# A change to a kernel

A Trainium2 kernel in Tile for eight cores. Each change is traced through the code before it is run; then its result is given, and at the end why.

## The inputs

From the reference program:

~~~python
D_MODEL = 1024
BATCH = 1
SEQ = 512
DEPTH = 2
DEC_BATCH = 1
DEC_SEQ = 512
PAST_LEN = 128
HEAD_DIM = 64
GRID_W = 64
NA_HEADS = 4
NA_WIN_H = 8
NA_WIN_W = 16
SW_HEADS = 4
SW_KV_HEADS = 2
SW_HALF_WINDOW = 128
SW_BLOCK = 128
DIL_PAIRS = ((128, 1), (512, 4), (2048, 16))
DIL_HEADS_PER_GROUP = 2
DIL_HEADS = DIL_HEADS_PER_GROUP * len(DIL_PAIRS)
DIFF_HEADS = 4
DIFF_HALF = HEAD_DIM // 2
DIFF_Q_BLOCK = 128
T5_BUCKETS = 32
T5_MAX_DIST = 128
T5_B0 = 0
T5_C0 = T5_B0 + SW_HEADS
T5_D0 = T5_C0 + DIL_HEADS
T5_HEADS = T5_D0 + DIFF_HEADS
A_W = 3 * NA_HEADS * HEAD_DIM
B_W = (SW_HEADS + 2 * SW_KV_HEADS) * HEAD_DIM
C_W = 3 * DIL_HEADS * HEAD_DIM
D_W = 3 * DIFF_HEADS * HEAD_DIM
PROJ_WIDTH = A_W + B_W + C_W + D_W
SPLIT_POINTS = (A_W, A_W + B_W, A_W + B_W + C_W)
MIX_WIDTH = (NA_HEADS + SW_HEADS + DIL_HEADS + DIFF_HEADS) * HEAD_DIM
D_FF = 2816
RMS_EPS = 1e-6
NEG_INF = -1e30
kernel_name = 'hybrid_parallel_heads_bidir_encoder'
_drawn_inputs = setup_float32
def setup_float32(seed: int = 0) -> dict:
    key = jax.random.key(0)
    ks = jax.random.split(key, 24)
    D = D_MODEL
    def nrm(k, shape, scale):
        return jax.random.normal(k, shape, jnp.float32) * scale
    return {
        'x_prompt': nrm(ks[0], (BATCH, SEQ, D), 1.0),
        'x_sample': nrm(ks[1], (DEC_BATCH, DEC_SEQ, D), 1.0),
        'c_prompt': nrm(ks[2], (BATCH, D), 1.0),
        'c_sample': nrm(ks[3], (DEC_BATCH, D), 1.0),
        'norm_attn_g': 1.0 + nrm(ks[4], (DEPTH, D), 0.05),
        'norm_ffn_g': 1.0 + nrm(ks[5], (DEPTH, D), 0.05),
        'w_ada': nrm(ks[6], (DEPTH, D, 6 * D), 0.5 * D ** -0.5),
        'b_ada': nrm(ks[7], (DEPTH, 6 * D), 0.02),
        'w_in': nrm(ks[8], (DEPTH, D, PROJ_WIDTH), D ** -0.5),
        'qkn_a': 1.0 + nrm(ks[9], (DEPTH, 2, HEAD_DIM), 0.05),
        'qkn_b': 1.0 + nrm(ks[10], (DEPTH, 2, HEAD_DIM), 0.05),
        'qkn_c': 1.0 + nrm(ks[11], (DEPTH, 2, HEAD_DIM), 0.05),
        'qkn_d': 1.0 + nrm(ks[12], (DEPTH, 2, DIFF_HALF), 0.05),
        'rpb_a': nrm(ks[13], (DEPTH, NA_HEADS, 2 * NA_WIN_H - 1, 2 * NA_WIN_W - 1), 0.1),
        'sink_b': nrm(ks[14], (DEPTH, SW_HEADS), 0.5),
        't5_table': nrm(ks[15], (T5_BUCKETS, T5_HEADS), 0.1),
        'lam_d': nrm(ks[16], (DEPTH, 4, DIFF_HALF), 0.1),
        'subln_d': 1.0 + nrm(ks[17], (DEPTH, HEAD_DIM), 0.05),
        'w_out': nrm(ks[18], (DEPTH, MIX_WIDTH, D), MIX_WIDTH ** -0.5),
        'w_up': nrm(ks[19], (DEPTH, D, 2 * D_FF), D ** -0.5),
        'conv_w': nrm(ks[20], (DEPTH, 3, 2 * D_FF), 0.3) + jnp.array([0.0, 1.0, 0.0], jnp.float32)[None, :, None],
        'conv_b': nrm(ks[21], (DEPTH, 2 * D_FF), 0.02),
        'w_down': nrm(ks[22], (DEPTH, D_FF, D), D_FF ** -0.5),
    }
def setup_float32(seed=0):
    import zlib
    import numpy as np
    out = dict(_drawn_inputs(seed))
    spreads = {}
    factors = {'norm_attn_g': 8.0,
     'qkn_a': 8.0,
     'qkn_b': 8.0,
     'qkn_c': 8.0,
     'qkn_d': 8.0,
     'rpb_a': 8.0,
     'sink_b': 8.0,
     't5_table': 8.0,
     'lam_d': 8.0,
     'subln_d': 7.085,
     'conv_b': 6.144}
    for name, (base, spread) in spreads.items():
        noise = np.random.default_rng([zlib.crc32(name.encode()), seed]).standard_normal(out[name].shape)
        drawn = base * np.exp(spread * noise) if base else spread * noise
        out[name] = __import__('jax').numpy.asarray(drawn.astype(out[name].dtype))
    for name, factor in factors.items():
        out[name] = (out[name] * factor).astype(out[name].dtype)
    return out
def setup_inputs():
    return {k: jnp.asarray(v).astype(jnp.bfloat16) for k, v in setup_float32(0).items()}
~~~

## The kernel

This version passes the check below. Parts that the changes do not touch are left out, as marked.

~~~python
import math
import numpy as np
import ml_dtypes
from concourse import bass, mybir
from concourse.libnrt import PhysicalAddress, logical_to_physical_core_id
from concourse.replica_groups import get_dma_mask_from_physical
F32 = mybir.dt.float32
F16 = mybir.dt.float16
I32 = mybir.dt.int32
BF = mybir.dt.bfloat16
ACT = mybir.ActivationFunctionType
ALU = mybir.AluOpType
AX = mybir.AxisListType
NARM = 512
NEG = -1e30
EPS = 1e-6
T5_THRESH = (1, 2, 3, 4, 5, 6, 7, 8, 12, 16, 23, 32, 46, 64, 91)
def input_shard_spec():
    return {}
def t5_bucket(rel):
    n = abs(int(rel))
    b = sum(1 for t in T5_THRESH if n >= t)
    return b + (16 if rel > 0 else 0)
# ... lines 24 to 95 left out
def send(cc, sem, src, slot):
    for arm in cc.tc.SwitchCoreId([mybir.EngineType.Pool], n=NARM):
        j, rt = routes(arm)
        cc.remote_dma_fused([
            bass.RemoteDMATransfer(
                dma_engine_mask=m, srcs=[src(jj)],
                dsts=[bass.Dst(slot(j), rid=pa.rid, pnc=pa.pnc, write_sem=sem.sem)])
            for jj, pa, m in rt])
def collective(tc, outs, sems):
    return tc.collective(replica_groups=[list(range(8))], alternate_barrier_sems=True, shared_outs=outs, sems=sems)
def kernel(tc, ins, outs):
# ... lines 107 to 113 left out
    V, S, G, T = nc.vector, nc.scalar, nc.gpsimd, nc.tensor
    cn = consts_np()
    dr = {k: nc.inline_tensor(np.ascontiguousarray(v), name="k_" + k) for k, v in cn.items()}
    with contextlib.ExitStack() as st:
        sb = st.enter_context(tc.sbuf_pool(name="sb", bufs=1))
# ... lines 119 to 125 left out
        def mmt():
            return pmm.tile([128, 512], F32, name="mm")
        def ipt():
            return pip.tile([128, 512], F32, name="ip")
        crow = sb.tile([16, 128], BF, name="crow")
        for s, nm in enumerate(("c_prompt", "c_sample")):
            sy.dma_start(out=crow[8 * s:8 * s + 8, :], in_=ins[nm][0, :].rearrange("(k p) -> k p", p=128))
        ident = sb.tile([128, 128], F32, name="ident")
        S.dma_start(out=ident[:], in_=dr["ident"][:, :])
        grow = sb.tile([32, 128], BF, name="grow")
        S.dma_start(out=grow[0:16, :], in_=ins["norm_attn_g"][:, :].rearrange("l (k p) -> (l k) p", p=128))
        S.dma_start(out=grow[16:32, :], in_=ins["norm_ffn_g"][:, :].rearrange("l (k p) -> (l k) p", p=128))
        bada = sb.tile([1, 2, 768], BF, name="mr")
        wada = [None, None]
        def gated(bi, on):
            if on is not None:
                tc.add_manual_dep(bi.ins, on.ins.name, mybir.DependencyInfo(mybir.DependencyClass.Sync, mybir.DependencyReason.DATA),
                                  reason="the load stays behind the exchange")
        def load_ada(l, on=None):
            wada[l] = sb.tile([128, 8, 768], BF, name="wd")
            for hf in range(2):
                gated(sy.dma_start(out=wada[l][:, 4 * hf:4 * hf + 4, :],
                                   in_=ins["w_ada"][l, 512 * hf:512 * hf + 512, bass.ds(pid * 768, 768)].rearrange("(k p) n -> p k n", p=128)), on)
        xin = sb.tile([128, 2, 1024], BF, name="xn")
        for s, nm in enumerate(("x_prompt", "x_sample")):
            sy.dma_start(out=xin[:, s, :], in_=ins[nm][0, bass.ds(j * 128, 128), :].rearrange("(i c) d -> c i d", c=4))
        flag = sb.tile([128, 2], F32, name="flag")
        sy.dma_start(out=flag[:], in_=dr["flag"][bass.ds(pid, 1), :].broadcast_to([128, 2]))
        hsel = sb.tile([16, 640], BF, name="usAB")
# ... lines 155 to 157 left out
        selc = sb.tile([32, 8], F32, name="selc")
        sy.dma_start(out=selc[:], in_=dr["sel"][bass.ds(pid * 32, 32), :])
        wout = sb.tile([128, 9, 1024], BF, name="wout")
        W = {}
        HEADS = ((j * 64, 256), None, (2432 + j * 64, 256), (1280 + hh * 64, 384), (1408 + hh * 64, 384), (1536 + hh * 64, 384))
        def win_part(l, slots, on=None):
            for (t, h) in slots:
                if h == 1:
                    off = 768 + (j * 64 if t == 0 else 256 + 128 * (t - 1) + kv * 64)
                else:
                    off = HEADS[h][0] + HEADS[h][1] * t
                gated(sy.dma_start(out=W["in"][:, :, 6 * t + h, :],
                                   in_=ins["w_in"][l, :, bass.ds(off, 64)].rearrange("(k p) n -> p k n", p=128)), on)
        def new_win():
            W["in"] = sb.tile([128, 8, 18, 64], BF, name="win")
        def load_wout(l, on=None):
            w = ins["w_out"]
            for h, c0, c1, r in ((0, 0, 3, 0), (1, 0, 3, 256), (0, 1, 4, 896), (1, 1, 4, 512), (0, 2, 5, 640), (1, 2, 5, 768),
                                 (0, 6, 7, 128), (1, 6, 7, 384)):
                gated(sy.dma_start(out=wout[64 * h:64 * h + 64, c0:c1 + 1:c1 - c0, :],
                                   in_=w[l, r:r + 128, :].rearrange("(a p) n -> p a n", p=64)), on)
            gated(sy.dma_start(out=wout[:, 8, :], in_=w[l, 1024:1152, :]), on)
        def load_wup(l, on=None):
            w = ins["w_up"]
            wup = W["up"] = sb.tile([128, 8, 2, 640], BF, name="wup")
            wupm = W["upm"] = sb.tile([128, 8, 2, 64], BF, name="wupm")
            for h in range(2):
                gated(sy.dma_start(out=wup[:, :, h, :],
                                   in_=w[l, :, bass.ds(2816 * h + j * 704, 640)].rearrange("(k p) n -> p k n", p=128)), on)
            for h in range(2):
                gated(sy.dma_start(out=wupm[:, :, h, :],
                                   in_=w[l, :, bass.ds(2816 * h + j * 704 + 640, 64)].rearrange("(k p) n -> p k n", p=128)), on)
        def load_wd(l, on=None):
            w = ins["w_down"]
            wd = W["d"] = sb.tile([128, 6, 1024], BF, name="wd")
            gated(sy.dma_start(out=wd[:, 0:5, :], in_=w[l, bass.ds(704 * j, 640), :].rearrange("(c p) n -> p c n", p=128)), on)
            gated(sy.dma_start(out=wd[0:64, 5, :], in_=w[l, bass.ds(704 * j + 640, 64), :]), on)
        new_win()
        win_part(0, [(0, 2), (0, 3), (1, 2), (1, 3)] + [(2, h) for h in range(6)])
        oh = sb.tile([34, 1024], BF, name="uc")
        tT = sb.tile([16, 34], BF, name="tT")
# ... lines 199 to 202 left out
        ohc = sb.tile([34, 256], BF, name="ohc")
        S.dma_start(out=ohc[:], in_=dr["ohc"][:, :])
        s0 = sb.tile([128, 3, 3], F16, name="s0")
        b0 = sb.tile([38, 3, 2, 128], F16, name="b0")
        qrow = sb.tile([2, 2, 3, 128], BF, name="usD")
        amask = sb.tile([128, 64], BF, name="amask")
        lamr = sb.tile([128, 2, 4, 32], BF, name="lamr")
        sinkr = sb.tile([128, 2], BF, name="sinkr")
        subr = sb.tile([128, 2, 64], BF, name="subr")
        def load_small():
# ... lines 213 to 221 left out
            sy.dma_start(out=subr[:].rearrange("p a b -> p (a b)"),
                         in_=ins["subln_d"][:, :].rearrange("(o a) b -> o (a b)", o=1).broadcast_to([128, 128]))
            sy.dma_start(out=amask[:], in_=dr["amask"][:, :])
        load_small()
        scra = nc.dram_tensor("scr_a", (2, 128 * 1920), BF)
        biasA = sb.tile([128, 14, 64], BF, name="biasA")
        rpbt = sb.tile([128, 15, 31], BF, name="rr")
        def load_rpb(l):
            sy.dma_start(out=rpbt[:].rearrange("p a b -> p (a b)"),
                         in_=ins["rpb_a"][l, bass.ds(j, 1), :, :].rearrange("o a b -> o (a b)").broadcast_to([128, 465]))
        def build_bias_a(l):
            rr = rpbt
            rp = sb.tile([128, 15, 128], BF, name="rp")
            G.memset(rp[:], 0.0)
            G.tensor_copy(rp[0:64, 0:14, 112:128], rr[0:64, 1:15, 0:16])
            G.tensor_copy(rp[0:64, 1:15, 0:15], rr[0:64, 1:15, 16:31])
            G.tensor_copy(rp[64:128, 0:14, 48:79], rr[64:128, 0:14, :])
            sy.dma_start(out=scra[l, :].rearrange("(p f) -> p f", p=128), in_=rp[:].rearrange("p a b -> p (a b)"))
            for c in range(4):
                o = scra[l, 127 + 1919 * c:128 + 1919 * c]
                sy.dma_start(out=biasA[32 * c:32 * c + 32, :, :],
                             in_=bass.AP(tensor=o.tensor, offset=o.offset, ap=[[4 * 1919, 32], [128, 14], [1, 64]]))
        def mask_bias_a():
            G.tensor_tensor(biasA[:], biasA[:], amask[:].unsqueeze(1).broadcast_to([128, 14, 64]), ALU.add)
        wz = wk4.tile([128, 512], F16, name="P")
        V.memset(wz[:], 0.0)
        def warm(n, src, lhs):
            p = ipt()
            for _ in range(n):
                T.matmul(p[:], lhsT=lhs, rhs=src, start=True, stop=True)
        warm(5, wz[:], wz[:, 0:128])
        ident16 = sb.tile([128, 128], F16, name="ident16")
        V.tensor_copy(ident16[:], ident[:])
        one4 = sb.tile([1, 4], F16, name="one4")
        V.memset(one4[:, 0:2], 1.0)
        V.memset(one4[:, 2:4], 0.0)
        def colform(rows, n):
            r32 = wk.tile([n, 128], F32, name="cf%d" % n)
            V.tensor_copy(r32[:], rows)
            p = mmt()
            T.transpose(p[:, 0:n], r32[:], ident[0:n, 0:n])
            return p
        def rsqrt(y, m, shape, tag, eng=None):
            E = eng or V
            t = wk.tile(shape, F32, name="nt" + tag)
# ... lines 267 to 277 left out
        cp = colform(crow[:], 16)
        warm(10, wz[:], wz[:, 0:128])
        ct = sb.tile([128, 16], F32, name="ct")
        V.tensor_copy(ct[:], cp[:, 0:16])
        ce = sb.tile([128, 16], F32, name="ce")
# ... lines 283 to 286 left out
        sl = sb.tile([128, 8, 4], F16, name="sl")
# ... lines 288 to 290 left out
        gcol = sb.tile([128, 32], F32, name="gcol")
        p = colform(grow[:], 32)
        V.tensor_copy(gcol[:], p[:, 0:32])
        warm(12, wz[:], wz[:, 0:128])
        x = sb.tile([128, 1024], F32, name="x")
        def build_x():
            for hf in range(2):
                cs = slice(512 * hf, 512 * hf + 512)
                S.activation(x[:, cs], xin[:, 0, cs], ACT.Copy, scale=flag[:, 0:1])
                V.scalar_tensor_tensor(x[:, cs], xin[:, 1, cs], flag[:, 1:2], x[:, cs], ALU.mult, ALU.add)
        mall = [None, None]
        modc = [sb.tile([128, 4, 8], F32, name="modc%d" % l) for l in range(2)]
        gates = [[None, None], [None, None]]
        def ada(l):
            msb = sb.tile([4, 768], F32, name="hs")
# ... lines 306 to 309 left out
            for c0, cw, p in halves:
                T.matmul(p[0:4, 0:cw], lhsT=one4[:], rhs=bada[:, l, c0:c0 + cw], start=False, stop=True)
            S.copy(msb[:, 0:384], halves[0][2][0:4, 0:384])
            S.copy(msb[:, 384:768], halves[1][2][0:4, 0:384])
            ma = mall[l] = sb.tile([32, 768], F32, name="mall%d" % l)
            with collective(tc, [ma[:]], 1) as cc:
                (recv,) = cc.sems
                cc.remote_dma_broadcast_einops(ma[:], msb[:], remote_sem=recv, repeat="R p f -> S (R p) f")
                cc.wait_inc(recv, 16, acquire=[ma[:]])
        def build_mod(l):
            ma = mall[l]
            p = mmt()
            for o in range(6):
                T.matmul(p[:, 8 * o:8 * o + 8], lhsT=ma[:, 128 * o:128 * o + 128], rhs=selc[:], start=True, stop=True)
            pc = wk.tile([128, 8, 6], F32, name="pc")
            V.tensor_copy(pc[:], p[:, 0:48].rearrange("p (o r) -> p r o", o=6))
            pf = pc[:].rearrange("p r o -> p (r o)")
            for i, m in enumerate((0, 1, 3, 4)):
                if i % 2 == 0:
                    V.tensor_copy(modc[l][:, i, :], pf[:, 8 * m:8 * m + 8])
                else:
                    n = i // 2
                    V.scalar_tensor_tensor(modc[l][:, i, :], pf[:, 8 * m:8 * m + 8], 1.0,
                                           gcol[:, 16 * n + 8 * l:16 * n + 8 * l + 8], ALU.add, ALU.mult)
        def build_gates(l, which=((0, 2), (1, 5))):
            ma = mall[l]
            for n, m in which:
                g = sb.tile([128, 1024], F16, name="gate%d" % n)
                c = 0
                while c < 1024:
                    r, o = divmod(1024 * m + c, 768)
                    w = min(768 - o, 1024 - c, 512)
                    p = mmt()
                    T.matmul(p[:, 0:w], lhsT=selc[:, r:r + 1].broadcast_to([32, 128]), rhs=ma[:, o:o + w], start=True, stop=True)
                    S.copy(g[:, c:c + w], p[:, 0:w])
                    c += w
                gates[l][n] = g
        qcol = sb.tile([128, 3, 2], F32, name="qcol")
        nlam = sb.tile([128, 2], F32, name="nlam")
        subg = sb.tile([128, 2, 64], F32, name="subg")
        sink = sb.tile([128, 2], F32, name="sink")
        nsink = sb.tile([128, 2], F32, name="nsink")
        def setup_q():
            qpr = sb.tile([2, 3, 128], F32, name="usAB")
            V.tensor_tensor(qpr[:], qrow[:, 0], qrow[:, 1], ALU.mult)
            V.tensor_scalar(qpr[:], qpr[:], 0.125, None, ALU.mult)
            V.tensor_scalar(qpr[:, 2, 0:64], qpr[:, 2, 0:64], 8.0 / math.sqrt(32.0), None, ALU.mult)
            return qpr
        def setup_qcol(qpr):
            p = mmt()
            for t in range(3):
                T.transpose(p[:, 2 * t:2 * t + 2], qpr[:, t, :], ident[0:2, 0:2])
            V.tensor_copy(qcol[:].rearrange("p a b -> p (a b)"), p[:, 0:6])
        def setup_rest():
            lt = sb.tile([128, 2, 2, 32], F32, name="lt")
            lv = lamr[:].rearrange("p l (a b) e -> p l a b e", b=2)
            V.tensor_tensor(lt[:], lv[:, :, :, 0, :], lv[:, :, :, 1, :], ALU.mult)
            ls = sb.tile([128, 2, 2], F32, name="ls")
            V.tensor_reduce(ls[:], lt[:], AX.X, ALU.add)
            S.activation(ls[:], ls[:], ACT.Exp)
            V.tensor_tensor(nlam[:], ls[:, :, 1], ls[:, :, 0], ALU.subtract)
            for l in range(2):
                li = 0.8 - 0.6 * math.exp(-0.3 * l)
                V.tensor_scalar(nlam[:, l:l + 1], nlam[:, l:l + 1], -li, None, ALU.add)
                V.tensor_scalar(subg[:, l, :], subr[:, l, :], 1.0 - li, None, ALU.mult)
            V.tensor_copy(sink[:], sinkr[:])
            V.tensor_scalar(nsink[:], sink[:], -1.0, None, ALU.mult)
        bias = {}
        scr = nc.dram_tensor("scr_t5", (5, 128 * 1024), BF)
        t5b = sb.tile([34, 5, 128], BF, name="usC0")
        def bias_heads():
            for c0, w in ((0, 512), (512, 128)):
                p = ipt()
                T.matmul(p[0:34, 0:w], lhsT=tT[:], rhs=hsel[:, c0:c0 + w], start=True, stop=True)
                S.copy(t5b[:].rearrange("p a b -> p (a b)")[:, c0:c0 + w], p[0:34, 0:w])
        bvec = {}
        BT = ("B", "C0", "D", "C1", "C2")
        def bias_rows(i):
            cls = i >= 3
            if i != 4:
                bvec["v"] = sb.tile([128, 512 if cls else 1024], BF, name=("ms1", "mt", "mr1", "ms2")[i])
            o0 = 256 if i == 4 else 0
            vec = bvec[i] = bvec["v"]
            for hf in range(1 if cls else 2):
                p = ipt()
                w = 256 if cls else 512
                T.matmul(p[:, 0:w], lhsT=t5b[:, i, :], rhs=(ohc if cls else oh)[:, w * hf:w * hf + w], start=True, stop=True)
                (V.tensor_copy if (i + hf) % 2 else S.copy)(vec[:, o0 + w * hf:o0 + w * hf + w], p[:, 0:w])
        def bias_write(i, on):
            if i >= 3:
                o0 = 256 * (i - 3)
                gated(sy.dma_start(out=scr[i, 0:128 * 256].rearrange("(p f) -> p f", p=128), in_=bvec[i][:, o0:o0 + 256]), on)
            else:
                gated(sy.dma_start(out=scr[i, :].rearrange("(p f) -> p f", p=128), in_=bvec[i][:]), on)
        for i in range(5):
            bias[BT[i]] = sb.tile([128, 128 if i >= 3 else 896], BF, name="bias" + BT[i])
        def bias_read(i):
            bt = bias[BT[i]]
            if i >= 3:
                sy.dma_start(out=bt[:], in_=scr[i, 127:127 + 128 * 255].rearrange("(p f) -> p f", p=128)[:, 0:128])
            else:
                o = scr[i, 127:128]
                sy.dma_start(out=bt[:], in_=bass.AP(tensor=o.tensor, offset=o.offset, ap=[[1023, 4], [4 * 1023, 32], [1, 896]]))
        ccol = [None, None]
        def load_conv(l):
            cr = sb.tile([44, 128], BF, name="cr")
            for h in range(2):
                o = 2816 * h + j * 704
                sy.dma_start(out=cr[20 * h:20 * h + 15, :],
                             in_=ins["conv_w"][l, :, bass.ds(o, 640)].rearrange("a (c p) -> a c p", p=128))
                sy.dma_start(out=cr[20 * h + 15:20 * h + 20, :],
                             in_=ins["conv_b"][l, bass.ds(o, 640)].rearrange("(c p) -> c p", p=128))
                sy.dma_start(out=cr[40:43, 64 * h:64 * h + 64], in_=ins["conv_w"][l, :, bass.ds(o + 640, 64)])
                sy.dma_start(out=cr[43:44, 64 * h:64 * h + 64],
                             in_=ins["conv_b"][l:l + 1, bass.ds(o + 640, 64)])
            return cr
        def build_conv(l, cr):
            p = colform(cr[:], 44)
            cc_ = sb.tile([128, 44], F32, name="ccol%d" % l)
            V.tensor_copy(cc_[:], p[:, 0:44])
            V.tensor_scalar(cc_[:, 20:40], cc_[:, 20:40], 0.5, None, ALU.mult)
            V.tensor_scalar(cc_[64:128, 40:44], cc_[64:128, 40:44], 0.5, None, ALU.mult)
            ccol[l] = cc_
        ssq = sb.tile([128, 2], F32, name="ssq")
        def square(hf):
            sq = sb.tile([128, 512], BF, name="sqj")
            S.activation(sq[:], x[:, 512 * hf:512 * hf + 512], ACT.Square, scale=1.0 / 32, accum_out=ssq[:, hf:hf + 1])
        def norm_scale():
            m = wk.tile([128, 1], F32, name="nm")
            V.scalar_tensor_tensor(m[:], ssq[:, 0:1], EPS, ssq[:, 1:2], ALU.add, ALU.add)
            r = wk.tile([128, 1], F32, name="nr")
            rsqrt(r[:], m[:], [128, 1], "1")
            xn = sb.tile([128, 1024], F32, name="xn")
            for hf in range(2):
                V.tensor_scalar(xn[:, 512 * hf:512 * hf + 512], x[:, 512 * hf:512 * hf + 512], r[:], None, ALU.mult)
            return xn
        def norm_turn(xn):
            ps = [mmt(), mmt()]
            for hf in range(2):
                for q in range(4):
                    k = 4 * hf + q
                    o = 256 * hf + 128 * (q % 2)
                    T.transpose(ps[q // 2][:, o:o + 128], xn[:, 128 * k:128 * k + 128], ident[:])
            return ps
# ... lines 454 to 466 left out
        vsb = sb.tile([128, 4, 4, 64], F16, name="vsb")
        vcl = sb.tile([128, 4, 128], F16, name="vcl")
        PEv, ACTv, DVEv = mybir.EngineType.PE, mybir.EngineType.Activation, mybir.EngineType.DVE
        ACC = {}
        qm = [sb.tile([128, 24], F32, name="qm%d" % i) for i in range(2)]
        qy = [sb.tile([128, 24], F32, name="qy%d" % i) for i in range(2)]
        qyr = [sb.tile([128, 4, 38], F16, name="qyr%d" % i) for i in range(2)]
# ... lines 474 to 476 left out
        def stat(n, w=4):
            if n not in ACC:
                ACC[n] = sb.tile([128, w], F32, name="st_" + n)
            return ACC[n]
# ... lines 481 to 485 left out
        ada(0)
        warm(4, wz[:], wz[:, 0:128])
        ps0 = norm_turn(xn0)
        bias_heads()
        bias_rows(2)
        build_mod(0)
        cr = None
        for l in range(2):
            hs = sb.tile([128, 2, 8, 128], F16, name="hs")
            hr = sb.tile([128, 2, 4, 8, 128], F16, name="hrcv")
            ht = sb.tile([128, 8, 128], F32, name="ht")
            if l:
                xn = norm_scale()
                warm(8, rs[1][:, 3, :], ident16[:])
                ps = norm_turn(xn)
            else:
                ps = ps0
            with collective(tc, [hr[:, 0], hr[:, 1]], 3) as cc:
                for hf in range(2):
                    ks = slice(4 * hf, 4 * hf + 4)
                    modulate(l, 0, ps, hs[:, 0], (hf,))
                    send(cc, cc.sems[hf], lambda jj: hs[:, 0, ks], lambda r: hr[:, 0, r, ks])
                modulate(l, 0, ps, ht)
                for hf in range(2):
                    V.tensor_tensor(hs[:, 1, 4 * hf:4 * hf + 4, :], ht[:, 4 * hf:4 * hf + 4, :],
                                    hs[:, 0, 4 * hf:4 * hf + 4, :], ALU.subtract)
                send(cc, cc.sems[2], lambda jj: hs[:, 1], lambda r: hr[:, 1, r])
                for hf in range(2):
                    cc.wait_inc(cc.sems[hf], 16, acquire=[hr[:, 0, :, 4 * hf:4 * hf + 4]])
                cc.wait_inc(cc.sems[2], 16, acquire=[hr[:, 1]])
            if l == 0:
                qpr = setup_q()
                setup_rest()
            warm(5, hs[:, 0, 0:4, :], ident16[:])
            vraw = sb.tile([128, 4, 128], F16, name="vraw")
            gate0 = [None]
            def vproj(r):
                p = mmt()
                for k in range(8):
                    T.matmul(p[:, 0:384], lhsT=hr[:, 0, r, k, :], rhs=W["in"][:, k, 12:18, :], start=(k == 0), stop=(k == 7))
                S.copy(vsb[:, r, :, :], p[:, 0:256].rearrange("p (a b) -> p a b", b=64))
                S.copy(vraw[:, r, :], p[:, 256:384])
            def vperm():
                p = mmt()
                for c in range(4):
                    for r in range(4):
                        T.matmul(p[32 * r:32 * r + 32, 128 * c:128 * c + 128], lhsT=ident16[:, c:128:4], rhs=vraw[:, r, :],
                                 start=True, stop=True)
                V.tensor_copy(vcl[:].rearrange("p a b -> p (a b)"), p[:])
            qkh = sb.tile([128, 6, 512], F16, name="g16")
            qkl = sb.tile([128, 6, 512], F16, name="gr")
            acc = {}
            raw = {}
            def proj_items(t):
                def piece(z, hf, k0):
                    def f():
# ... lines 542 to 549 left out
                        if hf == 1 and k0 == 4:
                            sq = wk.tile([128, 512], F16, name="sqk%d" % z)
                            S.activation(sq[:], acc[z][:], ACT.Square, scale=0.125)
                            pr = wk.tile([128, 512], F32, name="praw%d" % z)
# ... lines 554 to 557 left out
            def norm_items(t):
# ... lines 559 to 561 left out
                def f1():
                    pm = mmt()
                    for z in range(2):
                        for r in range(4):
                            T.matmul(pm[:, 6 * r + 3 * z:6 * r + 3 * z + n], lhsT=raw[(t, z)][0][:, 128 * r:128 * r + 128],
                                     rhs=s0[:, t, 0:n], start=True, stop=True)
                    mv = m[:].rearrange("p (a b) -> p a b", b=3)
                    pv = pm[:, 0:24].rearrange("p (a b) -> p a b", b=3)
                    V.tensor_scalar(mv[:, :, 0:n], pv[:, :, 0:n], EPS, None, ALU.add)
                    E = V if t == 2 else G
# ... lines 572 to 575 left out
                def f2():
                    pt = mmt()
                    pv = pt[:].bitcast(F16)
                    for r in range(4):
                        T.transpose(pv[0:38, 128 * r:128 * r + 128], yr[:, r, :], ident16[:])
                    rr = wk.tile([38, 512], F16, name="rrow")
                    V.tensor_copy(rr[:], pv[0:38, 0:512])
                    box["rr"] = rr
                def views(z):
                    a = raw[(t, z)][1][:]
                    if t == 1:
                        return (lambda h: h.rearrange("p (c u) -> p c u", c=4)), a.rearrange("p (u c) -> p c u", c=4)
                    if z == 0:
                        return (lambda h: h.rearrange("p (b c i) -> p b c i", b=4, c=4)), a.rearrange("p (b i c) -> p b c i", b=4, c=4)
                    return (lambda h: h), a
                def f3():
                    for z in range(2):
                        pb = mmt()
                        T.matmul(pb[:], lhsT=b0[:, t, z, :], rhs=box["rr"][:], start=True, stop=True)
                        pr = raw[(t, z)][1]
                        V.tensor_tensor(pr[:], pr[:], pb[:], ALU.mult)
                        drip()
                        view, src = views(z)
                        S.copy(view(qkh[:, 2 * t + z, :]), src)
                def f4():
                    for z in range(2):
                        view, src = views(z)
                        V.tensor_tensor(view(qkl[:, 2 * t + z, :]), src, view(qkh[:, 2 * t + z, :]), ALU.subtract)
                        drip()
                return [f1, f2, f3, f4]
            micro = []
            def drip(n=2):
                for _ in range(n):
                    if micro:
                        micro.pop(0)()
            ms1 = sb.tile([128, 4, 256], F16, name="ms1")
            ms2 = sb.tile([128, 4, 128], F16, name="ms2")
# ... lines 613 to 619 left out
            NEGS = {"D0": lambda b: junk[:, b:b + 1], "D1": lambda b: junk[:, 4 + b:5 + b], "A": lambda b: junk[:, b:b + 1],
                    "B": lambda b: nB[:, b:b + 1], "C0": lambda b: n3[:, b, 0, 0:1]}
            DENS = {"D0": lambda b: dD[:, 0, b:b + 1], "D1": lambda b: dD[:, 1, b:b + 1], "A": lambda b: dAB[:, b, 0:1],
                    "B": lambda b: dAB[:, b, 1:2], "C0": lambda b: n3[:, b, 0, 1:2]}
            cur = {}
            def score(ps):
                for i in range(3):
                    for (p, a0, a1, tt, q0, kk, ww) in ps:
                        qa = (qkl if i == 1 else qkh)[a0:a1, 2 * tt, q0:q0 + 128]
                        ka = (qkl if i == 2 else qkh)[a0:a1, 2 * tt + 1, kk:kk + ww]
                        T.matmul(p, lhsT=qa, rhs=ka, start=(i == 0), stop=(i == 2))
            scr4 = sb.tile([128, 4, 512], F32, name="rr_")
            turn = [0]
            def probs(p, bi, init, ng, ds_, P):
                turn[0] += 1
                sc = scr4[:, turn[0] % 4, 0:P.shape[1]]
                V.tensor_tensor_reduce(sc, p, bi, -1.0, init, ALU.add, ALU.min, ng)
                S.activation(P, sc, ACT.Exp, bias=ng, scale=-1.0, accum_out=ds_)
                drip()
            def dense_step(maps, ui, last, early=None):
                box = {}
                def f_s():
                    ps = []
                    for (nm, r0, r1, t, b, lo_, hi_, bi, init, u) in maps:
                        w = 128 * (hi_ - lo_)
                        ps.append((mmt()[:, 0:w], r0, r1, t, 128 * b, 128 * lo_, w))
                    score(ps)
                    box["P"] = []
                    for (p, *_, w), (nm, r0, r1, t, b, lo_, hi_, bi, init, u) in zip(ps, maps):
                        P = wk4.tile([128, 512], F16, name="P")
                        probs(p, bi, init, NEGS[nm](b), DENS[nm](b), P[:, 0:w])
                        box["P"].append(P)
                def f_t():
                    pt = ppt.tile([128, 2, 512], F16, name="pt")
                    PT = box["PT"] = wk.tile([128, 2, 512], F16, name="PT")
# ... lines 655 to 666 left out
                def f_p():
                    if ui not in cur:
                        cur[ui] = pu.tile([128, 2, 4, 64], F32, name="u")
                    U = cur[ui]
# ... lines 671 to 677 left out
                    elif last:
                        us = cur["us" + ui] = sb.tile([128, 2, 4, 64], F32, name="us" + ui)
# ... lines 680 to 685 left out
            nd = sb.tile([128, 4, 2, 2], F32, name="nd")
            def class_step(last, mid):
                box = {}
                def f_s():
                    ps = [mmt(), mmt()]
                    box["P"] = Ps = [wk4.tile([128, 512], F16, name="P") for _ in range(2)]
                    for c in range(4):
                        cs = slice(128 * c, 128 * c + 128)
                        score([(ps[m][:, cs], 64 * m, 64 * m + 64, 1, 128 * c, 128 * c, 128) for m in range(2)])
                    mid()
                    for c in range(4):
                        cs = slice(128 * c, 128 * c + 128)
                        for m in range(2):
                            probs(ps[m][:, cs], bias["C%d" % (m + 1)][:], 1e30, nd[:, c, m, 0:1], nd[:, c, m, 1:2], Ps[m][:, cs])
                def f_t():
                    pt = ppt.tile([128, 2, 512], F16, name="pt")
                    PT = box["PT"] = wk.tile([128, 2, 512], F16, name="PT")
                    for m in range(2):
                        for c in range(4):
                            T.transpose(pt[:, m, 128 * c:128 * c + 128], box["P"][m][:, 128 * c:128 * c + 128], ident16[:])
                    V.tensor_copy(PT[:], pt[:])
                def f_p():
                    U = mmt()[:].rearrange("p (m b d) -> p m b d", m=2, b=4)
# ... lines 709 to 722 left out
            uc = sb.tile([128, 2, 4, 64], F32, name="uc")
            full = lambda b: (0, 4)
            band = lambda b: (max(0, b - 1), min(4, b + 2))
            def toep(nm, b, lo_, hi_):
                return bias[nm][:, 384 - 128 * b + 128 * lo_:384 - 128 * b + 128 * hi_]
            def early_d():
                rd = stat("rd", 8)
                micro.append(lambda: V.reciprocal(rd[:], stat("dD", 8)[:]))
                micro.append(lambda: V.tensor_scalar(rd[:, 4:8], rd[:, 4:8], nlam[:, l:l + 1], None, ALU.mult))
            def fin_d():
# ... lines 733 to 735 left out
                sD, rD = stat("sD"), stat("rD")
                G.tensor_tensor(us[:], us[:], rd[:].rearrange("p (m b) -> p m b", m=2).unsqueeze(3).broadcast_to([128, 2, 4, 64]), ALU.mult)
                G.tensor_tensor(us[:, 0], us[:, 0], us[:, 1], ALU.add)
                G.tensor_tensor(us[:, 1], us[:, 0], us[:, 0], ALU.mult)
                def rest():
                    V.tensor_reduce(sD[:], us[:, 1], AX.X, ALU.add)
                    G.tensor_tensor(us[:, 0], us[:, 0], subg[:, l, :].unsqueeze(1).broadcast_to([128, 4, 64]), ALU.mult)
                    G.tensor_scalar(sD[:], sD[:], 1.0 / 64, EPS, ALU.mult, ALU.add)
                    rsqrt(rD[:], sD[:], [128, 4], "d", G)
                    G.tensor_tensor(ms1[:, :, 0:64], us[:, 0], rD[:].unsqueeze(2).broadcast_to([128, 4, 64]), ALU.mult)
                return rest
            def early_ab(b):
                S.activation(eB[:, b:b + 1], nB[:, b:b + 1], ACT.Exp, bias=sink[:, l:l + 1])
                micro.append(lambda: V.tensor_tensor(dAB[:, b, 1:2], eB[:, b:b + 1], dAB[:, b, 1:2], ALU.add))
                micro.append(lambda: V.reciprocal(rAB[:, b, :], dAB[:, b, :]))
            def fin_ab(b, U):
                micro.append(lambda: V.tensor_tensor(ms2[:, b, :].rearrange("p (m d) -> p m d", m=2), U[:, :, b, :],
                                                     rAB[:, b, :].unsqueeze(2).broadcast_to([128, 2, 64]), ALU.mult))
            def fin_c():
                us = cur["usC0"]
# ... lines 756 to 758 left out
                nC = lambda g: n3[:, :, g, 0]
                b3 = lambda a: a[:].unsqueeze(2).broadcast_to([128, 4, 3])
                micro.append(lambda: V.tensor_tensor(mn[:], nC(1), nC(2), ALU.min))
                micro.append(lambda: V.tensor_tensor(mn[:], mn[:], nC(0), ALU.min))
# ... lines 763 to 768 left out
                def out():
                    G.tensor_tensor(ms1[:, :, 64:128], us[:, 0], wg[:, :, 0].unsqueeze(2).broadcast_to([128, 4, 64]), ALU.mult)
                    for m in range(2):
                        G.tensor_tensor(ms1[:, :, 128 + 64 * m:192 + 64 * m], uc[:, m],
                                        wg[:, :, m + 1].unsqueeze(2).broadcast_to([128, 4, 64]), ALU.mult)
                    send(cc, cc.sems[0], lambda jj: ms1[:, jj, :], lambda r: mr1[:, r, :])
                micro.append(out)
# ... lines 776 to 781 left out
            for bb in (0, 2):
                steps.append(dense_step([
                    ("C0", 64, 128, 2, b, *band(b), toep("C0", b, *band(b)), 1e30, 0) for b in (bb, bb + 1)],
                    "C0", (lambda: None) if bb == 2 else None))
            steps.append(class_step(fin_c, lambda: (ny[1](), ny[2]())))
            for b in range(4):
                lo_, hi_ = band(b)
                steps.append(dense_step([
                    ("A", 0, 64, 0, b, 0, 4, biasA[:, 6 - 2 * b:14 - 2 * b, :].rearrange("p a b -> p (a b)"), 1e30, 0),
                    ("B", 64, 128, 0, b, lo_, hi_, toep("B", b, lo_, hi_), nsink[:, l:l + 1], 1)],
                    "AB", (lambda U, b=b: fin_ab(b, U)), (lambda b=b: early_ab(b))))
            px, pz, py = proj_items(2), proj_items(1), proj_items(0)
            nx, nz, ny = norm_items(2), norm_items(1), norm_items(0)
            mr1 = sb.tile([128, 4, 256], F16, name="mr1")
            mr2 = sb.tile([128, 4, 128], F16, name="mr2")
            for n, i in enumerate((0, 4, 1, 5, 2, 3, 6, 7)):
                px[i]()
                if l == 0 and n == 2:
                    setup_qcol(qpr)
            if l == 0:
                bias_write(2, gate0[0])
# ... lines 803 to 824 left out
            if l == 0:
                for i in (1, 3, 4, 0):
                    bias_write(i, None)
                for i in (1, 3, 4, 0):
                    bias_read(i)
                build_bias_a(0)
                load_wout(0, gate0[0])
                load_ada(1, gate0[0])
            load_wup(l, gate0[0])
            if l == 0:
                gf = [[lambda: build_gates(0, ((0, 2),))], [lambda: build_gates(0, ((1, 5),))]]
            else:
                gf = [[lambda: build_gates(1, ((1, 5),))], [lambda: build_conv(1, cr)]]
            fills = [[pz[3], pz[4], pz[5], mask_bias_a], [pz[6], pz[7], py[0], nz[0]], [py[1], py[2], py[3]],
                     [nz[1], py[4], py[5], py[6], nz[2]], [py[7], nz[3], ny[0]], [], [ny[3]], *gf]
            n = len(steps)
            with collective(tc, [mr1[:], mr2[:]], 2) as cc:
                for i in range(n + 2):
                    if i < n:
                        steps[i][0]()
                    if 0 <= i - 1 < n:
                        steps[i - 1][1]()
                    for f in (fills[i] if i < len(fills) else []):
                        f()
# ... lines 849 to 851 left out
                    if 5 <= i < n:
                        warm(3, qkh[:, 4, :], ident16[:])
                    for f in todo:
                        f()
# ... lines 856 to 859 left out
            if l == 0:
                cr = load_conv(0)
            mt = sb.tile([128, 9, 128], F16, name="mt")
            dd = sb.tile([128, 128], F16, name="dd")
# ... lines 864 to 866 left out
            def residual(p, n, hf):
                t = wk.tile([128, 512], F32, name="praw0")
                cs = slice(512 * hf, 512 * hf + 512)
                V.tensor_tensor(t[:], p[:], gates[l][n][:, cs], ALU.mult)
                (V if hf else G).tensor_tensor(x[:, cs], x[:, cs], t[:], ALU.add)
                square(hf)
            po = [mmt(), mmt()]
            for i, part in enumerate(parts):
# ... lines 875 to 877 left out
                for q, (src, c) in enumerate(part):
                    T.transpose(pv[:, 128 * q:128 * q + 128], src, ident16[:])
                V.tensor_copy(mt[:, o:o + len(part), :].rearrange("p a b -> p (a b)"), pv[:, 0:128 * len(part)])
                for hf in range(2):
# ... lines 882 to 886 left out
            hs2 = sb.tile([128, 8, 128], F16, name="hs")
            xn = norm_scale()
            warm(8, mt[:, 0:4, :], ident16[:])
            ps = norm_turn(xn)
            h2 = sb.tile([128, 4, 8, 128], F16, name="hrcv")
# ... lines 892 to 898 left out
            if l == 0:
                build_conv(0, cr)
                ada(1)
            else:
                prm = sb.tile([128, 128], F32, name="ms1")
                prm16 = sb.tile([128, 128], F16, name="ms2")
                for q in (prm, prm16):
                    V.tensor_copy(q[:].rearrange("p (i c) -> p c i", c=4), ident[:].rearrange("p (c i) -> p c i", c=4))
                warm(8, hs2[:, 0:4, :], ident16[:])
            load_wd(l, gate0[0])
            g16 = sb.tile([128, 4, 6, 128], F16, name="g16")
            up0 = [None]
            def up(lhs, ks=range(8), p=None):
                p = p or mmt()
                for k in ks:
                    g0 = T.matmul(p[:], lhsT=lhs(k), rhs=h2[:, :, k, :], start=(k == 0), stop=(k == 7))
                    up0[0] = up0[0] or g0
                return p
            def conv(p, cw, o):
                S.activation(o[:], p[:], ACT.Identity, bias=cw[3], scale=cw[1])
                V.scalar_tensor_tensor(o[:, 1:512], p[:, 0:511], cw[0], o[:, 1:512], ALU.mult, ALU.add)
                V.scalar_tensor_tensor(o[:, 0:511], p[:, 1:512], cw[2], o[:, 0:511], ALU.mult, ALU.add)
            def canon(a):
                return a.rearrange("p (b i c) -> p b c i", b=4, c=4)
            def flat(a):
                return a.rearrange("p (b c i) -> p b c i", b=4, c=4)
            def blk(a):
                return a.rearrange("p (b t) -> p b t", b=4)
# ... lines 927 to 930 left out
            def glu(c, act, fin):
                n = 128 if c < 5 else 64
                uv = wk.tile([128, 512], F32, name="praw0")
                ug = wk.tile([128, 512], F32, name="praw1")
# ... lines 935 to 950 left out
                def act2():
                    th = box["th"] = wk.tile([128, 512], F32, name="PT")
                    S.activation(flat(th[0:n, :]), canon(ug[0:n, :]), ACT.Tanh)
                    pr = box["pr"] = wk.tile([128, 512], F32, name="pr")
                    (V if c == 4 else G).tensor_tensor(flat(pr[0:n, :]), canon(uv[0:n, :]), canon(ug[0:n, :]), ALU.mult)
                def fin2():
                    V.scalar_tensor_tensor(g16[0:n, :, c, :], blk(box["th"][0:n, :]), 1.0, blk(box["pr"][0:n, :]), ALU.add, ALU.mult)
                return act2, fin2
            rs = [sb.tile([128, 4, 512], F16, name=n_) for n_ in ("hs", "xn")]
            rr_ = sb.tile([128, 2, 4, 512], F16, name="rr_")
            if l == 1:
                xb = sb.tile([128, 1024], BF, name="ht")
            def down(hf, b, p, cs):
                for c in cs:
                    kk = 128 if c < 5 else 64
                    T.matmul(p[:], lhsT=g16[0:kk, b, c, :], rhs=W["d"][0:kk, c, 512 * hf:512 * hf + 512],
                             start=(c == 5), stop=(c == 4))
            def shed(hf, b, p):
                if b % 2:
                    S.copy(rs[hf][:, b, :], p[:])
                else:
                    V.tensor_copy(rs[hf][:, b, :], p[:])
            if l == 1:
                xall = sb.tile([128, 2, 8, 512], BF, name="win")
                G.memset(xall[:].bitcast(F32), 0.0)
            with collective(tc, [rr_[:, 0], rr_[:, 1]] + ([xall[:, 0], xall[:, 1]] if l else []), 4 if l else 2) as cc:
                act, fin = glu(5, lambda: None, lambda: None)
                if l == 0:
                    cr = load_conv(1)
                    new_win()
                    load_rpb(1)
# ... lines 982 to 987 left out
                ps = [mmt() for _ in range(4)]
                for c in (5, 0, 1, 2, 3):
                    for b in range(4):
                        down(0, b, ps[b], (c,))
                fin()
                for b in range(4):
                    down(0, b, ps[b], (4,))
                    shed(0, b, ps[b])
                send(cc, cc.sems[0], lambda jj: rs[0][:, jj], lambda r: rr_[:, 0, r])
                for b in range(4):
                    p = mmt()
                    down(1, b, p, (5, 0, 1, 2, 3, 4))
                    shed(1, b, p)
                send(cc, cc.sems[1], lambda jj: rs[1][:, jj], lambda r: rr_[:, 1, r])
                for hf in range(2):
                    cc.wait_inc(cc.sems[hf], 16, acquire=[rr_[:, hf]])
                if l == 0:
                    build_mod(1)
                    build_gates(1, ((0, 2),))
                else:
                    px_ = []
                    for hf in range(2):
                        p = ipt()
                        T.matmul(p[:], lhsT=prm[:], rhs=x[:, 512 * hf:512 * hf + 512], start=True, stop=True)
                        px_.append(p)
                for hf in range(2):
                    p = mmt()
                    for r in range(4):
                        T.matmul(p[:], lhsT=(prm16 if l else ident16)[:], rhs=rr_[:, hf, r, :], start=(r == 0), stop=(r == 3))
                    if l == 0:
                        residual(p, 1, hf)
                        continue
                    cs = slice(512 * hf, 512 * hf + 512)
                    t = wk.tile([128, 512], F32, name="praw0")
# ... lines 1022 to 1040 left out
~~~

## The check

Each version is built for the chip and then run in the instruction-level simulator with its race detector on. The run must end, and the outputs must be finite and agree with the reference within bounds. A version can fail by a data race, a semaphore race, a deadlock, NaN or inf, wrong values, a read of memory that it has not written, or a refusal by the build. The simulator fills memory that was never written with NaN and refuses most reads of bytes that still belong to an earlier tile. Tile gives a tile its slot at its first write; tiles of one tag take their slots in the order in which the code first writes them, while other ready work may be reordered; a deadlock over slots is found when the kernel is built.

## Change 1, to the kernel above

~~~diff
--- before.py
+++ after.py
@@ -331,8 +331,11 @@
                     n = i // 2
                     V.scalar_tensor_tensor(modc[l][:, i, :], pf[:, 8 * m:8 * m + 8], 1.0,
                                            gcol[:, 16 * n + 8 * l:16 * n + 8 * l + 8], ALU.add, ALU.mult)
+        selc16 = sb.tile([32, 8], F16, name="selc16")
+        V.tensor_copy(selc16[:], selc[:])
         def build_gates(l, which=((0, 2), (1, 5))):
-            ma = mall[l]
+            ma = sb.tile([32, 768], F16, name="usAB")
+            V.tensor_copy(ma[:], mall[l][:])
             for n, m in which:
                 g = sb.tile([128, 1024], F16, name="gate%d" % n)
                 c = 0
@@ -340,7 +343,7 @@
                     r, o = divmod(1024 * m + c, 768)
                     w = min(768 - o, 1024 - c, 512)
                     p = mmt()
-                    T.matmul(p[:, 0:w], lhsT=selc[:, r:r + 1].broadcast_to([32, 128]), rhs=ma[:, o:o + w], start=True, stop=True)
+                    T.matmul(p[:, 0:w], lhsT=selc16[:, r:r + 1].broadcast_to([32, 128]), rhs=ma[:, o:o + w], start=True, stop=True)
                     S.copy(g[:, c:c + w], p[:, 0:w])
                     c += w
                 gates[l][n] = g
@@ -350,7 +353,7 @@
         sink = sb.tile([128, 2], F32, name="sink")
         nsink = sb.tile([128, 2], F32, name="nsink")
         def setup_q():
-            qpr = sb.tile([2, 3, 128], F32, name="usAB")
+            qpr = sb.tile([2, 3, 128], F32, name="rp")
             V.tensor_tensor(qpr[:], qrow[:, 0], qrow[:, 1], ALU.mult)
             V.tensor_scalar(qpr[:], qpr[:], 0.125, None, ALU.mult)
             V.tensor_scalar(qpr[:, 2, 0:64], qpr[:, 2, 0:64], 8.0 / math.sqrt(32.0), None, ALU.mult)
@@ -515,8 +518,12 @@
                 cc.wait_inc(cc.sems[2], 16, acquire=[hr[:, 1]])
             if l == 0:
                 qpr = setup_q()
+                build_gates(0)
                 setup_rest()
-            warm(5, hs[:, 0, 0:4, :], ident16[:])
+            else:
+                warm(2, hs[:, 0, 0:4, :], ident16[:])
+                build_gates(1, ((1, 5),))
+            warm(1, hs[:, 0, 0:4, :], ident16[:])
             vraw = sb.tile([128, 4, 128], F16, name="vraw")
             gate0 = [None]
             def vproj(r):
@@ -831,12 +838,8 @@
                 load_wout(0, gate0[0])
                 load_ada(1, gate0[0])
             load_wup(l, gate0[0])
-            if l == 0:
-                gf = [[lambda: build_gates(0, ((0, 2),))], [lambda: build_gates(0, ((1, 5),))]]
-            else:
-                gf = [[lambda: build_gates(1, ((1, 5),))], [lambda: build_conv(1, cr)]]
             fills = [[pz[3], pz[4], pz[5], mask_bias_a], [pz[6], pz[7], py[0], nz[0]], [py[1], py[2], py[3]],
-                     [nz[1], py[4], py[5], py[6], nz[2]], [py[7], nz[3], ny[0]], [], [ny[3]], *gf]
+                     [nz[1], py[4], py[5], py[6], nz[2]], [py[7], nz[3], ny[0]], [], [ny[3]], []]
             n = len(steps)
             with collective(tc, [mr1[:], mr2[:]], 2) as cc:
                 for i in range(n + 2):
@@ -994,6 +997,8 @@
                     down(0, b, ps[b], (4,))
                     shed(0, b, ps[b])
                 send(cc, cc.sems[0], lambda jj: rs[0][:, jj], lambda r: rr_[:, 0, r])
+                if l == 0:
+                    build_conv(1, cr)
                 for b in range(4):
                     p = mmt()
                     down(1, b, p, (5, 0, 1, 2, 3, 4))
~~~

### Trace

1. The hunks, in order.
 - H1: new tile `selc16` [32, 8] F16 (own tag, 16 bytes a partition) with a VectorE copy from `selc`. `build_gates` gets a local `ma` [32, 768] F16 under tag "usAB", filled from `mall[l]`.
 - H2: the gate matmul takes `selc16` as `lhsT`; its `rhs` is now the F16 `ma`.
 - H3: `qpr` moves from tag "usAB" to tag "rp".
 - H4: after the first collective, layer 0 runs `build_gates(0)` between `setup_q` and `setup_rest`; layer 1 runs `warm(2)` and `build_gates(1, ((1, 5),))`. The shared `warm(5)` becomes `warm(1)`.
 - H5: `gf` is gone; `fills` ends in one `[]`.
 - H6: `build_conv(1, cr)` moves into layer 0's down projection, after the first send.

2. `selc16`. Who writes its source? `sy.dma_start(out=selc[:], in_=dr["sel"]...)` stands before the new `V.tensor_copy(selc16[:], selc[:])`, and Tile adds the wait for that DMA. All 32 by 8 elements are copied. Its first reader is the first `build_gates` call, later in the code. The tag adds 16 bytes a partition before padding; the full space total cannot be formed because tile declarations are left out, and the growth is small.

3. Tag "usAB", bufs=1. Its printed writers are `hsel` [16, 640] BF, 1280 bytes, and now `ma` of 768 × 2 = 1536 bytes. The old `qpr` was 3 × 128 × 4 = 1536 bytes, so the slot size does not grow. Could `ma` be written while `hsel` is still wanted? The printed reader of `hsel` is `rhs=hsel[:, c0:c0 + w]` in `bias_heads`, called before the layer loop. The first `ma` write is in layer 0 after the collective, so it waits for two matmuls already ahead on the PE.
 The next `ma` is `build_gates(1, ((0, 2),))` in layer 0's last collective, and the third is layer 1's call. Each is read only by gate matmuls inside the same call, which free it. `f_p` is partly left out and names `"us" + ui`; if it allocated "usAB" for the AB steps, that tile would fall in the attention phase, between whole `build_gates` calls, so first writes still follow code order.

4. `mall[l]` is now read by VectorE rather than by PE in the gates. Does the remote write order that read? `cc.wait_inc(recv, 16, acquire=[ma[:]])` in `ada` covers the whole [32, 768] tile, and Tile orders later accesses on any engine behind the acquire. `mall0` and `mall1` are separate tags, so layer 1's call still finds `mall[1]` after layer 0's call has used it.

5. The gate matmul: `lhsT` is [32, 128] with column step 0, `rhs` is [32, w] at up to 512 columns; both are F16. The former operand was fp32, so this weight load may now use Fast Weight Load. The Trainium skill page on TensorE gives its column step range as -1,023 to 1,024, and 0 lies in it. A start at `selc16[:, r:r + 1]` is a multiple of 2 bytes, which is the element size.
 Indices for m=2: 1024·2 = 2048 gives r=2, o=512, w=256; c=256 gives r=3, o=0, w=512; c=768 gives r=3, o=512, w=256; c ends at 1024. For m=5: 5120 gives r=6, o=512, w=256; then r=7, w=512; then r=7, o=512, w=256. Every slice stays within 768, and r stays at most 7. The output is F32 in one PSUM bank with `start=True, stop=True`.

6. Values. Is F16 wide enough for `mall`? The ada product has weights of scale 0.5·D^-0.5 over 1024 terms plus a bias of 0.02, so entries are of order one or less, well inside F16. Rounding costs about 2^-11 relative per row. The result is stored in `g`, which is already F16 in the passing code, so this adds an error of the same size as the existing one. `consts_np` is left out, so the entries of `sel` are not seen. They serve in `build_mod` as a selection over the 32 rows, and nothing printed suggests entries that F16 would harm. `build_mod`, which feeds scores through the norm, keeps the fp32 `selc` and the fp32 `ma` of its own scope.

7. `qpr` under tag "rp". The other printed tile of that tag is `rp` [128, 15, 128] BF, 3840 bytes, so 1536 bytes fit. `setup_q` writes `qpr` in layer 0; its last reader is `setup_qcol(qpr)` at n == 2 of the `px` loop. `build_bias_a(0)` follows that loop, so `G.memset(rp[:], 0.0)` waits for those transposes. Can the wait close a cycle? The transposes need `qpr` from VectorE, `ident` and a "mm" slot. None of these needs `rp`, `biasA` or a Pool instruction later than the memset. The wait is one-directional.

8. Gate tags. `build_gates(0)` with the default `which` fills "gate0" and "gate1" early in layer 0. `residual(p, 0, hf)`, if used in the attention part as its `gates[l][n]` suggests, reads "gate0" before `build_gates(1, ((0, 2),))` writes it again at the end of layer 0. `residual(p, 1, hf)` in layer 0 reads "gate1" after that call, which touches only "gate0". Layer 1's gate1 write comes after layer 0's FFN residual in code order. All first writes are therefore in order. Layer 1's early call writes only "gate1", leaving `gates[1][0]` intact.

9. "mm" slots at the new place. After the collective, the two `ps` tiles have had their last read in `modulate(l, 0, ps, ht)` as far as printed; `modulate` is left out. Each gate piece holds one "mm" tile, freed by `S.copy(g[:, c:c + w], p[:, 0:w])`. Neither that copy nor its matmul waits on a later "mm" tile, so slots rotate without a cycle. `warm` uses "ip", a separate tag.

10. `fills`: it has 8 lists now, and index 7 is empty. `fills[i] if i < len(fills) else []` guards larger i. No removed function there released a semaphore or produced a gate operand for a load; `gated` uses `gate0[0]`, a different object despite the tag's name.

11. `build_conv(1, cr)` in layer 0. Which `cr` does it see? `cr = load_conv(1)` runs earlier in the same collective block under `l == 0`, after `build_conv(0, cr)` consumed the older tile, so the bytes are the layer 1 rows. The DMAs fill rows 0 to 39 whole and rows 40 to 43 in two 64-column halves, so all 44 rows are written before `colform` reads them. The result goes to "ccol1", which does not overlay the "ccol0" that layer 0 uses. The call comes after all four `shed(0, b, ps[b])`, so its "mm" tile takes a slot whose reader is already queued.
 A remaining question is whether the PE can stall on the `cr` DMA for ever: the DMA needs the "cr" slot, freed by the earlier VectorE copy in `build_conv(0)`, and printed loads before it on SP do not wait for this transpose. Layer 1 no longer calls `build_conv`, and `ccol[1]` is already set.

12. Weighing. No step found a fault. The riskiest new access is `ma` in the "usAB" slot after `hsel`, closed by `bias_heads()` standing before the layer loop; next is `qpr` in "rp", closed by `setup_qcol(qpr)` preceding `build_bias_a(0)`. The residual risk lies in unseen uses of those tags and in tight space. The forecast is that the version passes.

Verdict before the run: it passes the check (chance of passing: 90 in 100).

### Result

The version passed the check.

## Why change 1 passed

A near version deadlocked:

~~~text
concourse.bass_interp.DeadlockException: Deadlock detected!
Tile usAB_1933 (needed by I-1934, InstTensorCopy from kernel.py::338) is waiting for a slot of tag 'usAB' (without tag= or offset=, a tile's tag is its name) of pool 'sb' (bufs=1); all of that tag's slots are held by usAB_1929.
Tile mr1_1984 (needed by I-2212, InstRemoteDMABroadcastHostgenTriggerAnt from kernel.py::844) is waiting for a slot of tag 'mr1' (without tag= or offset=, a tile's tag is its name) of pool 'sb' (bufs=1); all of that tag's slots are held by mr1_344.
If the tiles on a line above must be live at the same time, raise bufs= for their tag or give some of them another tag.
[cut]
~~~

From that version to this one:

~~~diff
--- before.py
+++ after.py
@@ -354,5 +354,5 @@
         nsink = sb.tile([128, 2], F32, name="nsink")
         def setup_q():
-            qpr = sb.tile([2, 3, 128], F32, name="usAB")
+            qpr = sb.tile([2, 3, 128], F32, name="rp")
             V.tensor_tensor(qpr[:], qrow[:, 0], qrow[:, 1], ALU.mult)
             V.tensor_scalar(qpr[:], qpr[:], 0.125, None, ALU.mult)
~~~

The change could most easily have broken at the one slot of tag `usAB`. `build_gates(0)` now runs straight after `qpr = setup_q()`, and its second new line, `V.tensor_copy(ma[:], mall[l][:])`, makes the first write into `ma`, a tile of that tag. `qpr` is still live there: its last printed reader is `setup_qcol(qpr)`, called at `n == 2` of the `px` loop, later in the code.

The line that keeps it right is `qpr = sb.tile([2, 3, 128], F32, name="rp")`. In the near version the only difference is `name="usAB"` on that line. Its message says `usAB_1933`, needed by an `InstTensorCopy` from `kernel.py::338`, waits for the slot held by `usAB_1929`. Counted from the hunk headers, line 338 is `V.tensor_copy(ma[:], mall[l][:])`, so the waiting tile is `ma`. The numbers 1930 to 1932 fit the three VectorE instructions of `setup_q`, so the holder is `qpr`. In code order the first write of `ma` stands before the transposes that free `qpr`. Those transposes write an `mmt()` tile, and the gate matmuls, which read `ma`, write earlier `mmt()` tiles. Tiles of one tag are first written in code order, so the transposes cannot pass the gates and the wait never ends. The order rule is in the statement of the check; the message names the tag and the holder.

Under tag `rp` the next printed owner is the tile of `build_bias_a(0)`, called after `setup_qcol(qpr)`, so that wait is met. `usAB` then passes from `hsel`, last read in `bias_heads()` before the layer loop in the printed code, to `ma`. The `mr1` line in the message is likely a consequence: its holder is likely the tile of `bias_rows(2)`, which `bias_write(2, gate0[0])` reads only after the `px` loop, behind the stuck gates.

On a chip. No chip run of this version is shown, and a pass in the simulator leaves that open.

The trace in hindsight. The forecast was right. Step 7 decided it: it followed `qpr` to `setup_qcol(qpr)` and set `build_bias_a(0)` behind that. It treated the move only as a possible new risk and did not say what leaving "usAB" prevents; the last step ranked it second, after `hsel`.

Step 3's sizes hold: 640 × 2 = 1280, 768 × 2 = 1536, 3 × 128 × 4 = 1536. Step 5's pieces recount correctly for m=2 and m=5, and step 7's 15 × 128 × 2 = 3840 is right.

Step 3 (`f_p`), step 6 (`sel` entries), step 8 (first `residual`) and step 9 (`modulate`) rested in part on left-out lines. The pass settles the doubts about those tags and about space for this build.

To carry over: when a helper that allocates from a one-slot tag is called earlier, list every tile of that tag still awaiting a later reader at the new call; a holder whose last read comes afterwards in code and waits behind work that needs the new tile calls for a cure such as another tag or a higher `bufs=`.
